# A change to a kernel

A Trainium2 kernel in raw Bass. Each change is traced through the code before it is run; then its result is given, and at the end why.

## The inputs

From the reference program:

~~~python
D_MODEL = 1024
BATCH = 1
SEQ = 256
DEPTH = 2
DEC_BATCH = 8
DEC_SEQ = 8
PAST_LEN = 1024
PAGE_SIZE = 128
H_A = 6
H_B = 6
H_C = 4
N_HEADS_TOT = H_A + H_B + H_C
D_HEAD = D_MODEL // N_HEADS_TOT
D_MIX = N_HEADS_TOT * D_HEAD
D_C = D_HEAD // 2
H_IDX = 8
D_IDX = D_HEAD
TOPK_MAX = 256
DIL_CFG = ((128, 1), (512, 4), (2048, 16))
A_WIN = 2048
N_BUCKETS = 32
MAX_DIST = 128
D_FF = 4 * D_MODEL
Q_BLOCK = 128
DN_ALPHA = (2 * DEPTH) ** 0.25
DN_BETA = (8 * DEPTH) ** -0.25
LN_EPS = 1e-5
PROJ_SIZES = (H_A * D_HEAD, H_A * D_HEAD, H_A * D_HEAD,
              H_B * D_HEAD, H_B * D_HEAD, H_B * D_HEAD,
              H_IDX * D_IDX, D_IDX, H_IDX,
              H_C * 2 * D_C, H_C * 2 * D_C, H_C * 2 * D_C)
N_IN = sum(PROJ_SIZES)
kernel_name = 'hybrid_dilated_dsa_diff_decoder'
~~~

The reference program's inputs, by name, type and shape:

~~~text
x_prompt: float32 [1, 256, 1024]
x_sample: float32 [8, 8, 1024]
cache_a_k: float32 [2, 8, 1024, 6, 64]
cache_a_v: float32 [2, 8, 1024, 6, 64]
cache_b_k: float32 [2, 80, 128, 6, 64]
cache_b_v: float32 [2, 80, 128, 6, 64]
cache_b_ik: float32 [2, 80, 128, 64]
cache_c_k: float32 [2, 80, 128, 4, 2, 32]
cache_c_v: float32 [2, 80, 128, 4, 64]
page_table: int32 [8, 8]
c_prompt: float32 [1, 1024]
c_sample: float32 [8, 1024]
rel_bias: float32 [32, 16]
w_ada_mix: float32 [2, 1024, 3072]
b_ada_mix: float32 [2, 3072]
w_in: float32 [2, 1024, 3656]
lam: float32 [2, 4, 32]
subln_g: float32 [2, 64]
w_o: float32 [2, 1024, 1024]
ln1_g: float32 [2, 1024]
ln1_b: float32 [2, 1024]
w_ada_mlp: float32 [2, 1024, 3072]
b_ada_mlp: float32 [2, 3072]
w_up: float32 [2, 1024, 4096]
w_down: float32 [2, 4096, 1024]
ln2_g: float32 [2, 1024]
ln2_b: float32 [2, 1024]
~~~

## The kernel

This version passes the check below. Parts that the changes do not touch are left out, as marked.

~~~python
import math
from contextlib import ExitStack
import numpy as np
import concourse.bass as bass
from concourse import mybir
F32 = mybir.dt.float32
BF16 = mybir.dt.bfloat16
I32 = mybir.dt.int32
ALU = mybir.AluOpType
ACT = mybir.ActivationFunctionType
AX_X = mybir.AxisListType.X
ds = bass.ds
P = 128
# ... lines 14 to 41 left out
QI, QA, QB, QC, KA, KB, KC, KI, WI = 0, 4, 7, 10, 12, 15, 18, 20, 21
# ... lines 43 to 45 left out
ADA_T, V_T, FEAT_T, WO_T, UP_T, DOWN_T = 24, 8, 20, 8, 32, 32
# ... lines 47 to 50 left out
WO_AT = ADA2_AT + ADA_T
UP_AT = WO_AT + WO_T
DOWN_AT = UP_AT + UP_T
TILES = DOWN_AT + DOWN_T
AT = {"mix": 0, "v": V_AT, "feat": FEAT_AT, "mlp": ADA2_AT, "wo": WO_AT, "up": UP_AT, "down": DOWN_AT}
# ... lines 56 to 66 left out
LATE = [QC + 1, KC + 1, QB, QB + 1, QB + 2, KB, KB + 1, KB + 2]
MADE = INDEXED + [KI, WI] + FEATS + LATE
# ... lines 69 to 89 left out
MID = [[("feat", l, m) for m in LATE] for l in range(DEPTH)]
PLACED_BY_ACT = range(5)
PARTS = {9: 4, 10: 5, 12: 6, 13: 7}
# ... lines 93 to 125 left out
    def __init__(self, sem, per, depth=0, each=1):
        self.sem, self.per, self.each, self.spare = sem, per, each, depth * each
# ... lines 128 to 141 left out
def repeat(ap, n):
    return bass.AP(ap.tensor, ap.offset, [*[list(x) for x in ap.ap], [0, n]])
def program(nc, a, out):
    ctx = ExitStack()
    with ctx:
        def sb(name, shape, dt=F32):
            return ctx.enter_context(nc.sbuf_tensor(name, shape, dt))
        def sem(name):
            return ctx.enter_context(nc.semaphore(name))
# ... lines 151 to 177 left out
        znew = sb("znew", [P, 2 * (TS - NT) + NT])
        ptbuf = sb("ptbuf", [P, 9 * P])
        PT = ptbuf[:, :].rearrange("p (j r) -> p j r", j=9)
        osb = sb("osb", [P, P])
        workbuf = sb("workbuf", [P, 2 * WIDTH])
        work, scores = workbuf[:, 0:WIDTH], workbuf[:, WIDTH:2 * WIDTH]
        low, high = slice(0, TS), slice(TS, P)
        ahead = [x.rearrange("p (k m) -> p k m", k=KD)
                 for m in range(6) for x in (big[:, KD * P * (4 + m):KD * P * (5 + m)],
                                             zT[:, :, :].rearrange("p z t -> p (z t)")[:, KD * P * m:KD * P * (m + 1)])]
        spare = [big[:, FF // P * T + KD * P * m:FF // P * T + KD * P * (m + 1)].rearrange("p (k m) -> p k m", k=KD)
                 for m in range(4)]
        more = [[x[:, KD * P * m:KD * P * (m + 1)].rearrange("p (k m) -> p k m", k=KD) for m in range(4)]
                for x in (big[:, 6 * KD * P:], zT[:, :, :].rearrange("p z t -> p (z t)"))]
        index = [x.rearrange("p (k m) -> p k m", k=KD)
                 for whole in (oT[:, :, :].rearrange("p k t -> p (k t)"), vp[:, :, :].rearrange("p e d -> p (e d)"))
                 for x in (whole[:, 0:KD * P], whole[:, KD * P:2 * KD * P])]
        late_home = {i: x.rearrange("p (k m) -> p k m", k=KD) for i, x in zip(HOMED, (
            wkibuf[:, 0:KD * P], zT[:, QI:QI + 4, :].rearrange("p z t -> p (z t)")[:, 0:KD * P],
            oT[:, 4:8, :].rearrange("p k t -> p (k t)")[:, 0:KD * P]))}
        parts = {m: hT[:, :, :].rearrange("p k t -> p (k t)")[:, 3 * P * i:3 * P * i + 3 * P].rearrange("p (k m) -> p k m", k=3)
                 for i, m in enumerate(PARTS.values())}
        ik = [x[:, 0:PAST].rearrange("p (j w) -> p j w", j=NPG)
              for x in (*(big[:, FF // P * T + PAST * s:FF // P * T + PAST * s + PAST] for s in range(6)),
                        workbuf, ptbuf)]
        sel = sb("sel", [P, WIDTH], BF16)
        ranks = sb("ranks", [P, TOPK_S])
        bound = sb("bound", [P, 2])
        psc = sb("psc", [P, 384])
        psel = sb("psel", [P, 384], BF16)
        adaT = sb("adaT", [P, 2 * DEPTH, 24, NCOND])
        par_all = sb("par_all", [P, DEPTH, NPAR])
        gain = sb("gain", [P, KD, NCOND])
        shift = sb("shift", [P, KD, NCOND])
        sq = sb("sq", [P, 2, T])
        rstd = sb("rstd", [P, T])
        tmp = sq[:, 0, :]
        ident = sb("ident", [P, P])
        ident16 = sb("ident16", [P, P], BF16)
        onesd = sb("onesd", [P, P])
        oneshd = sb("oneshd", [P, P])
        zscale = sb("zscale", [P, NZ])
        cT = sb("cT", [P, KD, NCOND])
        sgm = sb("sgm", [P, KD, NCOND])
        cz = sb("cz", [P, KD, G])
        relb = sb("relb", [34, H])
        relrep = sb("relrep", [34, P])
        rep = sb("rep", [HI, 2 * HI * NT])
        tmask = sb("tmask", [2 * HI * NT, TS])
        selB = sb("selB", [P, NB, G], BF16)
        turnO = sb("turnO", [P, 4 * 2 * NT])
        ismap1 = sb("ismap1", [P, 2])
        epsc = sb("epsc", [P, 1])
        smask = sb("smask", [TS, NT])
        lamb = S[:, 0, 0:DEPTH * 4 * DC].rearrange("p (l a d) -> p l a d", l=DEPTH, a=4)
        lp = S[:, 1, 0:DEPTH * 2 * DC].rearrange("p (e d) -> p e d", d=DC)
        ls = sb("ls", [P, DEPTH * 2])
        cmask = sb("cmask", [P, TP])
        ptab = sb("ptab", [1, NB * NPG], I32)
        wiq = sb("wiq", [P, 2, HI])
        m8 = sb("m8", [P, 2, 8])
        mx = sb("mx", [P, 2, 4])
        nmx = sb("nmx", [P, 2, 4])
        sm = sb("sm", [P, 2, 4])
        rs = sb("rs", [P, 2, 4])
        mxi, nmxi, smi, rsi = (sb(f"{n}i", [P, 4]) for n in ("mx", "nmx", "sm", "rs"))
        psel_at = [TP, 0]
        dist_s = nc.dram_tensor("dist_sample", [REP * H, NDIST], F32, kind="Internal").ap()
        psf = ctx.enter_context(nc.psum_tensor("psf", [P, 8 * 512], F32))
        bank = [psf[:, 512 * i:512 * i + 512] for i in range(8)]
        passed = sem("passed")
        ld_cond = sem("ld_cond")
        ld_begin = sem("ld_begin")
        ld_first = sem("ld_first")
        ld_page = sem("ld_page")
        ld_x = sem("ld_x")
        ld_const = sem("ld_const")
        ld_w = [sem(f"ld_w{s}") for s in range(RING)]
        ld_ahead = [sem(f"ld_ahead{m}") for m in range(6)]
        ld_up = [sem(f"ld_up{m}") for m in range(4)]
# ... lines 258 to 264 stand in the diff
        ld_v = [sem(f"ld_v{s}") for s in range(2)]
        ld_ck = [sem(f"ld_ck{s}") for s in range(2)]
        ld_cv = [sem(f"ld_cv{s}") for s in range(2)]
        ld_dist = sem("ld_dist")
        st_dist = sem("st_dist")
        st_a = sem("st_a")
        st_state = sem("st_state")
        st_y = sem("st_y")
        zeroed = sem("zeroed")
        dist_ps = sem("dist_ps")
        dist_sb = sem("dist_sb")
        rel_again = sem("rel_again")
        sig_exp = sem("sig_exp")
        silu_done = sem("silu_done")
        lam_sum = sem("lam_sum")
        lam_exp = sem("lam_exp")
        tile_used = sem("tile_used")
        ada_row = sem("ada_row")
        ada_tp = sem("ada_tp")
        ada_set = sem("ada_set")
        h_prompt = Signal(sem("h_prompt"), 2 * KD)
        h_sample = Signal(sem("h_sample"), 2 * KD)
        v_set = Signal(sem("v_set"), 8)
        z_ps = Signal(sem("z_ps"), 1)
        z_set = Signal(sem("z_set"), NZ, 2)
        wi_ps = Signal(sem("wi_ps"), 1)
        wi_set = Signal(sem("wi_set"), 1)
        pd_ps = Signal(sem("pd_ps"), 2 * HI)
        pd_relu = Signal(sem("pd_relu"), 2 * HI, 2)
        pd_acc = Signal(sem("pd_acc"), 2 * HI, 4)
        psel_set = Signal(sem("psel_set"), 1)
        qi_set = Signal(sem("qi_set"), 1)
        sn_ps = Signal(sem("sn_ps"), 1)
        sn_relu = Signal(sem("sn_relu"), 1)
        sd_ps = Signal(sem("sd_ps"), PAIRS)
        sd_relu = Signal(sem("sd_relu"), PAIRS, 1)
        sc_ps = Signal(sem("sc_ps"), PAIRS, 2)
        sc_sum = Signal(sem("sc_sum"), 1)
        sc_copied = Signal(sem("sc_copied"), 1)
        sel_set = Signal(sem("sel_set"), 1)
        q_set = Signal(sem("q_set"), UNITS)
        u_s = Signal(sem("u_s"), UNITS, 2, each=4)
        u_logit = Signal(sem("u_logit"), UNITS, 1)
        u_exp = Signal(sem("u_exp"), UNITS)
        u_tp = Signal(sem("u_tp"), UNITS, 1)
        u_tset = Signal(sem("u_tset"), UNITS, 1)
        u_nset = Signal(sem("u_nset"), UNITS)
        u_o = Signal(sem("u_o"), UNITS, 1, each=4)
        u_oset = Signal(sem("u_oset"), UNITS)
        u_ot = Signal(sem("u_ot"), UNITS)
        u_out = Signal(sem("u_out"), UNITS, 1)
        i_s = Signal(sem("i_s"), ITEMS, each=2)
        i_logit = Signal(sem("i_logit"), ITEMS, 1)
        i_exp = Signal(sem("i_exp"), ITEMS)
        i_p = Signal(sem("i_p"), ITEMS)
        i_tp = Signal(sem("i_tp"), ITEMS, 1)
        i_tset = Signal(sem("i_tset"), ITEMS)
        i_o = Signal(sem("i_o"), ITEMS, 1)
        i_out = Signal(sem("i_out"), ITEMS, 1)
        gn_sq = Signal(sem("gn_sq"), 2)
        gn_ps = Signal(sem("gn_ps"), 2)
        gn_std = Signal(sem("gn_std"), 2)
        gn_set = Signal(sem("gn_set"), 2)
        res_set = Signal(sem("res_set"), 2 * KD)
        ln_sq = Signal(sem("ln_sq"), 2 * KD)
        ln_acc = Signal(sem("ln_acc"), 2 * (KD - 1), 2)
        ln_m = Signal(sem("ln_m"), 2)
        ln_mm = Signal(sem("ln_mm"), 2)
        ln_msq = Signal(sem("ln_msq"), 2)
        ln_var = Signal(sem("ln_var"), 2)
        ln_std = Signal(sem("ln_std"), 2)
        ln_n = Signal(sem("ln_n"), 2 * KD)
        ln_x = Signal(sem("ln_x"), 2 * KD, 1)
        index_ps = sem("index_ps")
        late_ps = Signal(sem("late_ps"), len(HOMED))
        part_ps = Signal(sem("part_ps"), len(PARTS))
        part_set = Signal(sem("part_set"), len(PARTS))
        ln_mean = sem("ln_mean")
        ln_less = sem("ln_less")
        ln_y = sem("ln_y")
# ... lines 345 to 398 left out
        def _(sp):
            def load(t):
# ... lines 401 to 404 left out
                k0 = 3 if kind == "wo" and i in parts else 0
                sp.dma_start(ring[:, r % RING, k0:KD].rearrange("p k m -> p (k m)"),
                             a["tiles"][l * TILES + AT[kind] + i, :, P * k0:P * KD]).then_inc(ld_w[r % RING], 16)
            def load_ahead(m):
                kind, l, i = FIRST[RING + m]
                sp.dma_start(ahead[m].rearrange("p k m -> p (k m)"), a["tiles"][l * TILES + AT[kind] + i]
# ... lines 411 to 440 left out
                if n < HA + HB:
                    e, h = n // HA, n % HA
                    at = G * (h // 2) + NT * (h % 2)
                    sp.dma_start(sbias[e][at:at + NT, :],
                                 bass.AP(dist_s.tensor, n * row + NT - 1, [[H * NDIST - 1, NT], [1, L]])).then_inc(ld_dist, 16)
                elif n < HA + HB + 2 * HC:
                    r = n - HA - HB
                    at = 3 * G + r % HC * NT
                    sp.dma_start(sbias[r // HC][at:at + NT, :],
                                 bass.AP(dist_s.tensor, (HA + HB + r // 2) * row + NT - 1, [[H * NDIST - 1, NT], [1, L]])
                                 ).then_inc(ld_dist, 16)
                else:
                    p0 = n - HA - HB - 2 * HC
                    sp.dma_start(pbias[p0:P:P // REP],
                                 bass.AP(dist_s.tensor, DIST0 - P - p0, [[H * NDIST - P // REP, REP], [row, H], [1, TP]])
                                 ).then_inc(ld_dist, 16)
            sp.dma_start(cT[:], a["cond"]).then_inc(ld_cond, 16)
            for t in FIRST[:RING]:
                load(t)
            for m in range(4):
                load_ahead(m)
            sp.dma_start(xT[:], a["x"]).then_inc(ld_x, 16)
            for t in INDEX[0]:
                load(t)
            for m in range(4, 12):
                load_ahead(m)
            for l in range(DEPTH):
                if l:
                    sp.wait_ge(ln_n.sem, ln_n.done(l - 1, 2 * KD - 1))
                sp.dma_start(wkibuf[:], a["wki"][l].rearrange("p k m -> p (k m)")).then_inc(ld_wki, 16)
                if l == 0:
                    sp.wait_ge(ld_page, 16)
                    for b in range(4):
                        load_ik(l, b)
                at, d = None, 0
                for n, t in enumerate(PROJ[l]):
                    load(t)
                    if l == 0 and n == min(BIASES):
                        sp.wait_ge(st_dist, 16 * STORES)
                    if l == 0:
                        for i in BIASES.get(n, []):
                            load_bias(i)
                    if t[0] == "mix" or t[0] == "mlp":
                        continue
                    if d in (2, 3):
                        load_a(l, UNIT[0], 0, d - 2)
                    if d in (4, 5):
                        load_a(l, UNIT[0], 1, d - 4)
                    if d in (6, 7):
                        at = pages(0, CHECKED) if d == 6 else at
                        load_c(l, UNIT[0], at, d - 6)
                    if d in (9, 10):
                        if d == 9:
                            sp.wait_ge(sd_ps.sem, sd_ps.done(l, PAIRS - 1))
                        load_a(l, UNIT[1], 0, d - 9)
                    if d in (11, 12):
                        load_a(l, UNIT[1], 1, d - 11)
                    if d in (13, 14):
                        at = pages(1, CHECKED) if d == 13 else at
                        load_c(l, UNIT[1], at, d - 13)
                    d += 1
                for t in RINGED[l][:RING - 1]:
                    load(t)
                def load_late(i):
                    sp.dma_start(late_home[i].rearrange("p k m -> p (k m)"),
                                 a["tiles"][l * TILES + AT["feat"] + LATE[i]]).then_inc(ld_late[i], 16)
                sp.wait_ge(z_ps.sem, z_ps.done(l, 0))
                load_late(HOMED[0])
                sp.wait_ge(pd_ps.sem, pd_ps.done(l, 2 * HI - 1))
                load_late(HOMED[1])
                if l:
                    sp.wait_ge(index_ps, 4 * l)
                load_late(HOMED[2])
                def load_keys(u, at):
                    if u.second:
                        load_b(l, u, at, 0)
                    else:
                        load_a(l, u, 0, 0, 1)
                        load_c(l, u, at, 0)
                at = pages(2, CHECKED)
# ... lines 521 to 531 stand in the diff
                        sp.wait_ge(u_s.sem, u_s.done(l, u.n + 1))
                        load_keys(after, at)
                    if u.n + RING - 1 < len(RINGED[l]):
                        load(RINGED[l][u.n + RING - 1])
                    sp.wait_ge(u_o.sem, u_o.done(l, u.n))
                    if then.second:
                        load_b(l, then, was, 1)
                    else:
                        load_a(l, then, 1, 0, 1)
                    load_c(l, then, was, 1, range(NPG // 2 if then.second else NPG))
                for t in MIXOUT[l][:RING]:
                    load(t)
                sp.wait_ge(u_o.sem, u_o.done(l, UNITS - 1))
                for m in range(4):
                    sp.dma_start(spare[m].rearrange("p k m -> p (k m)"), a["tiles"][l * TILES + UP_AT + m]
                                 ).then_inc(ld_up[m], 16)
                def load_more(t, j):
                    kind, at, i = t
                    sp.dma_start(more[j][HOUSED[t]].rearrange("p k m -> p (k m)"), a["tiles"][at * TILES + AT[kind] + i]
                                 ).then_inc(ld_more[j], 16)
                for t in MORE[l]:
                    load_more(t, 0)
                for t in MIXOUT[l][RING:] + GAP[l]:
                    load(t)
                d = 4
                for t in MLP[l][4:]:
                    load(t)
                    if t[0] == "up" or t[0] == "down":
                        if d == 8:
                            sp.wait_ge(up_ps.sem, up_ps.done(l, 3))
                        if l + 1 < DEPTH and 8 <= d < 56 and d % 6 == 2:
                            load_ik(l + 1, d // 6 - 1)
                        if d % 2 == 1:
                            copy_cache(l, d // 2 - 2)
                        if d == 28:
                            sp.wait_ge(v_set.sem, v_set.done(l, 7))
                            sp.dma_start(out["vs"][l], vs[0:TS, :]).then_inc(st_state, 16)
                        if d == 30:
                            sp.dma_start(out["vp"][l], vp[:]).then_inc(st_state, 16)
                        if d == 34:
                            sp.wait_ge(z_set.sem, z_set.done(l, NZ - 1))
                            sp.dma_start(out["z"][l], zT[:, KA:KI + 1, :]).then_inc(st_state, 16)
                        if MORE2[l] and d in (53, 55, 56, 57):
                            load_more(MORE2[l][max(0, d - 54)], 1)
                        if l + 1 < DEPTH and d in (48, 50, 52, 54):
                            if d == 52:
                                sp.wait_ge(st_state, 48 * l + 48)
                            m = d // 2 - 24
                            sp.dma_start(index[m].rearrange("p k m -> p (k m)"),
                                         a["tiles"][(l + 1) * TILES + FEAT_AT + INDEXED[m]]).then_inc(ld_index[m], 16)
                        d += 1
                for t in GAP2[l]:
                    load(t)
                for n in range(4 * NB - 2, 4 * NB):
                    copy_cache(l, n)
            for k in range(1, KD, 2):
                if k < 6:
                    sp.wait_ge(ln_x.sem, ln_x.done(DEPTH - 1, KD + k))
                else:
                    sp.wait_ge(ln_y, 2)
                sp.dma_start(out["y"][:, k - 1:k + 1, :], xT[:, k - 1:k + 1, :]).then_inc(st_y, 16)
            sp.wait_ge(st_y, KD // 2 * 16)
            sp.wait_ge(st_a, DEPTH * 4 * NB * 16)
            sp.wait_ge(st_state, 48 * DEPTH)
        @block.gpsimd
        def _(pool):
            pool.memset(cz[:], 0.0)
            pool.drain()
            pool.sem_inc(zeroed, 1)
            pool.memset(epsc[:], EPS)
            for t in (qs, qi, wall, sel, selB, turnO, znew, *sbias):
                pool.memset(t[:], 0.0)
            pool.drain()
            pool.sem_inc(zeroed, 1)
            def modulate_sample(scale, add, k):
                hs = hT[:, k, TP:T].rearrange("p (b t) -> p b t", t=NT)
                pool.tensor_tensor(hs, xT[:, k, TP:T].rearrange("p (b t) -> p b t", t=NT),
                                   repeat(scale[:, k, 1:NCOND], NT), ALU.mult)
                pool.drain()
                pool.tensor_tensor(hs, hs, repeat(add[:, k, 1:NCOND], NT), ALU.add).then_inc(h_sample.sem, 1)
# ... lines 612 to 620 left out
            for l in range(DEPTH):
# ... lines 622 to 635 left out
                for u in UNIT:
# ... lines 637 to 639 left out
                    for half in range(2):
                        q = slice(64 * half, 64 * half + 64)
                        first = qs[q, u.s, NT * half:NT * half + NT]
                        pool.tensor_copy(bass.AP(first.tensor, first.offset, [list(first.ap[0]), [G, 3], [1, NT]]),
# ... lines 644 to 654 left out
        def _(act):
# ... lines 656 to 692 left out
            for l in range(DEPTH):
                if l:
                    act.wait_ge(st_state, 48 * l)
                def feature(m, ps):
                    if l and m in INDEXED:
                        act.wait_ge(index_ps, 4 * l - 4 + INDEXED.index(m) + 1)
                    elif m in LATE and LATE.index(m) in HOMED:
                        act.wait_ge(late_ps.sem, late_ps.done(l, HOMED.index(LATE.index(m))))
# ... lines 701 to 765 left out
                feature(LATE[0], late_bank(0))
# ... lines 767 to 802 left out
                def place_outputs(u):
                    act.wait_ge(u_ot.sem, u_ot.done(l, u.n))
                    t0 = TP + NT * u.b
                    for half in range(2):
                        q = slice(64 * half, 64 * half + 64)
                        first = bank[3][q, P + NT * half:P + NT * half + NT]
                        ins = act.activation(oT[q, u.o:u.o + 4, t0:t0 + NT],
                                             bass.AP(first.tensor, first.offset, [list(first.ap[0]), [2 * NT, 4], [1, NT]]),
# ... lines 811 to 816 left out
                for u in UNIT:
# ... lines 818 to 834 left out
                    if u.n + 1 < len(LATE):
                        feature(LATE[u.n + 1], late_bank(u.n + 1))
# ... lines 837 to 893 left out
        def _(pe):
# ... lines 895 to 966 left out
            for l in range(DEPTH):
# ... lines 968 to 973 left out
                else:
                    for m in range(4):
                        pe.wait_ge(ld_index[m], 16 * l)
                    for k in range(KD):
# ... lines 978 to 980 left out
                        for m in range(4):
                            ins = pe.matmul(in_bank(m)[:, 0:T], index[m][:, k, :], hT[:, k, :], start=k == 0, stop=k == KD - 1)
# ... lines 983 to 1092 left out
                    pe.sem_inc(passed, 1)
                    z0 = TS - NT - NT * u.b
                    for j in range(NPG // 2, NPG):
                        pe.transpose(bank[3 + j // 4][:, P * (j % 4):P * (j % 4) + P], S[:, 0, P * j:P * j + P], ident[:])
                    pe.transpose(bank[2][0:TS, 256:384], znew[:, z0:z0 + TS], ident[:])
                def turn_near(u):
                    if u.n:
                        pe.wait_ge(u_out.sem, u_out.free(l, u.n))
                    else:
                        pe.wait_ge(z_set.sem, z_set.done(l, MADE_AT[LATE[0]]))
                    pe.sem_inc(passed, 1)
                    for j in range(NPG // 2):
                        ins = pe.transpose(bank[3 + j // 4][:, P * (j % 4):P * (j % 4) + P], S[:, 0, P * j:P * j + P], ident[:])
                    ins.then_inc(u_tp.sem, 1)
                def values(u):
                    pe.wait_ge(u_tset.sem, u_tset.done(l, u.n))
                    values_wait(u)
                    for j in range(NPG + 1):
                        for c in range(4):
                            if j < NPG:
                                lhs = PT[:, j, G * c:G * c + G]
                                rhs = v_in[u.s][:, j, P * c:P * c + P] if c < 3 else cv_in[u.s][:, j, :]
                            else:
                                v0 = u.v + P * c if c < 3 else u.vc
                                lhs, rhs = PT[0:TS, j, G * c:G * c + G], vs[0:TS, v0:v0 + P]
                            ins = pe.matmul(bank[3][G * c:G * c + G, 0:P], lhs, rhs, start=j == 0, stop=j == NPG)
                            if j == NPG:
                                ins.then_inc(u_o.sem, 1)
                def turn_out(u):
                    pe.wait_ge(u_oset.sem, u_oset.done(l, u.n))
                    pe.matmul(bank[3][:, P:P + 64], osb[:], turnO[:], start=True, stop=True).then_inc(u_ot.sem, 1)
                def item_logits(n):
                    qt, g, w, maps = item(n)
                    pe.wait_ge(i_logit.sem, i_logit.free(l, n))
                    for i, at in enumerate(PARTS):
                        if n == SLOTS[at][0] + 1:
                            pe.wait_ge(part_set.sem, part_set.done(l, i))
                    if n < len(LATE):
                        pe.wait_ge(z_set.sem, z_set.done(l, MADE_AT[LATE[n]]))
                    for m in range(maps):
                        if m == 2:
                            pe.drain()
                        dst = bank[5 + m % 2][:, w * (m // 2):w * (m // 2) + w]
                        if g < 6:
                            q, cq, ck = slice(64 * m, 64 * m + 64), (QA, QB)[g // 3] + g % 3, (KA, KB)[g // 3] + g % 3
                        else:
                            q, cq, ck = slice(32 * m, 32 * m + 32), QC + g - 6, KC + g - 6
                        topk = 3 <= g < 6
                        if topk and m == 0:
                            pe.wait_ge(psel_set.sem, psel_set.done(l, 0))
                        ins = pe.matmul(dst, zT[q, cq, P * qt:P * qt + P], zT[q, ck, 0:w], start=True, stop=not topk)
                        if topk:
                            ins = pe.matmul(dst, ident16[:], psel[:, psel_at[qt]:psel_at[qt] + w], start=False, stop=True)
                        if m >= maps - 2:
                            ins.then_inc(i_s.sem, 1)
                def item_turn(n):
                    qt, g, w, maps = item(n)
                    pe.wait_ge(i_p.sem, i_p.done(l, n))
                    pe.wait_ge(i_out.sem, i_out.free(l, n))
                    for kt in range(w // P):
                        for e in range(2):
                            m = e if g < 6 else 2 * e
                            ins = pe.transpose(bank[7][:, 2 * P * kt + P * e:2 * P * kt + P * e + P],
                                               S[:, 1, w * m + P * kt:w * m + P * kt + P], ident[:])
                    ins.then_inc(i_tp.sem, 1)
                def item_outputs(n):
                    qt, g, w, maps = item(n)
                    pe.wait_ge(i_tset.sem, i_tset.done(l, n))
                    for kt in range(w // P):
                        for e in range(2):
                            ins = pe.matmul(bank[7][64 * e:64 * e + 64, P * e:P * e + P],
                                            vp[:, kt, P * g + 64 * e:P * g + 64 * e + 64],
                                            PTi[:, 2 * P * kt + P * e:2 * P * kt + P * e + P], start=kt == 0,
                                            stop=kt == w // P - 1)
                    ins.then_inc(i_o.sem, 1)
                def mix_out(m, *ks):
                    s = slot_of(MIXOUT[l][m])
                    for k in ks:
                        ins = pe.matmul(wo_bank(m)[:, 0:T], ring[:, s, k, :], oT[:, AT_O[k], :],
                                        start=k == (3 if m in parts else 0), stop=k == KD - 1)
# ... lines 1173 to 1179 stand in the diff
                def part_of_late(i, ks):
                    if i in HOMED:
                        pe.wait_ge(ld_late[i], 16 * l + 16)
                        tile = late_home[i]
                    else:
                        tile = ring[:, slot_of(MID[l][i])]
                    for k in ks:
                        ins = pe.matmul(late_bank(i)[:, 0:T], tile[:, k, :], hT[:, k, :], start=k == 0, stop=k == KD - 1)
                    return ins
                def head_sums(c):
                    pe.wait_ge(gn_sq.sem, gn_sq.done(l, c))
                    pe.matmul(gn_bank(c)[:, 0:T], oneshd[:], sq[:, c, :], start=True, stop=True).then_inc(gn_ps.sem, 1)
                turned, made = turned if l else None, 0
                for t in PROJ[l]:
                    kind, _, i = t
                    if kind == "mix" or kind == "mlp":
                        n = ada_tile(t)
                        turned = n if n is not None else turned
                        continue
                    if kind == "feat":
                        if made == 0 and l == 0:
                            pe.wait_ge(dist_sb, 3)
                        if made == 1:
                            pe.wait_ge(z_set.sem, z_set.done(l, MADE_AT[WI]))
                        elif made:
                            pe.wait_ge(z_set.sem, z_set.done(l, MADE_AT[FEATS[made - 2]]))
                        chunk(t, feat_bank(made), hT)
                    else:
                        g, s = i // 4, i % 4
                        if i == 0:
                            pe.wait_ge(z_set.sem, z_set.done(l, MADE_AT[FEATS[-1]]))
                            pe.wait_ge(sc_copied.sem, sc_copied.done(l, 0))
                        if i == 4:
                            pe.wait_ge(pd_relu.sem, pd_relu.done(l, 2 * HI - 1))
                            pe.wait_ge(v_set.sem, v_set.done(l, 3))
                        slot = slot_of(t)
                        for kk in range(2):
                            first, last = s + kk == 0, s == 3 and kk == 1
                            for h in range(2):
                                pe.matmul(bank[7][TS * h:TS * h + TS, 0:256], hT[:, 2 * s + kk, TP:T],
                                          wide(ring[:, slot], kk)[:, 256 * h:256 * h + 256], start=first, stop=last)
                        for kk in range(2):
                            first, last = s + kk == 0, s == 3 and kk == 1
                            for tt in range(2):
                                ins = pe.matmul(bank[v_bank(g, tt)], hT[:, 2 * s + kk, P * tt:P * tt + P],
                                                wide(ring[:, slot], kk), start=first, stop=last)
                        ins.then_inc(tile_used, 1)
                    beside(made)
                    made += 1
                    if turned is not None:
                        ada_turn(turned)
                        turned = None
                    if kind == "v" and i == V_T - 2:
                        logits(UNIT[0])
                chunk(MID[l][0], late_bank(0), hT)
                for u in UNIT[:-1]:
                    slots = SLOTS[u.n]
                    turn_far(u)
                    if u.n < NB:
                        turn_near(u)
                    elif len(SLOTS[u.n - 1]) == 1:
                        turn_out(UNIT[u.n - 1])
                    logits(UNIT[u.n + 1])
                    if slots[0]:
                        item_turn(slots[0] - 1)
                    item_logits(slots[0])
                    values(u)
                    if slots[0]:
                        item_outputs(slots[0] - 1)
                    if u.n in PARTS:
                        part_out(u.n)
                    if u.n + 1 < len(LATE):
                        pe.wait_ge(i_logit.sem, i_logit.done(l, slots[0]))
                        i = u.n + 1
                        part_of_late(i, range(KD // 2))
                        turn_out(u)
                        part_of_late(i, range(KD // 2, KD)).then_inc(late_ps.sem if i in HOMED else tile_used, 1)
                    elif u.n + 1 < NB or len(slots) > 1:
                        turn_out(u)
                    for k in slots[1:]:
# ... lines 1260 to 1270 left out
                values(u)
# ... lines 1272 to 1286 left out
                for m in range(4, KD):
                    pe.wait_ge(res_set.sem, res_set.done(l, m - 4))
                    mix_out(m, *range(3 if m in parts else 0, KD)).then_inc(tile_used, 1)
# ... lines 1290 to 1339 left out
        def _(dve):
# ... lines 1341 to 1379 left out
            dve.tensor_copy(relrep[:].rearrange("k (r h) -> k r h", h=H),
                            bass.AP(relb[:].tensor, relb[:].offset, [list(relb[:].ap[0]), [0, P // H], [1, H]])
# ... lines 1382 to 1411 left out
            def residual(l, j, m):
# ... lines 1413 to 1415 left out
                if j == 0 and m in parts:
# ... lines 1417 to 1493 left out
            def rank():
                other, holds, n = work[:, 0:TOPK_S], work[:, TOPK_S:2 * TOPK_S], TOPK_S
                for half, its in ((low, high), (high, low)):
                    last = ranks[its, n - 1:n]
                    dve.tensor_copy(other[half, :], bass.AP(last.tensor, last.offset, [list(last.ap[0]), [-1, n]]))
# ... lines 1499 to 1522 left out
            for l in range(DEPTH):
# ... lines 1524 to 1527 left out
                for e in range(2):
# ... lines 1529 to 1531 left out
                    ins = dve.tensor_tensor(
                        bass.AP(first.tensor, first.offset, [list(first.ap[0]), [TS + 2 * NT, PAIRS], [1, NT]]),
# ... lines 1534 to 1596 left out
                def place_outputs(u):
                    dve.wait_ge(u_ot.sem, u_ot.done(l, u.n))
                    t0 = TP + NT * u.b
                    for half in range(2):
                        q = slice(64 * half, 64 * half + 64)
                        first = bank[3][q, P + NT * half:P + NT * half + NT]
                        ins = dve.tensor_copy(oT[q, u.o:u.o + 4, t0:t0 + NT],
                                              bass.AP(first.tensor, first.offset, [list(first.ap[0]), [2 * NT, 4], [1, NT]]))
# ... lines 1605 to 1670 left out
                for u in UNIT[:-1]:
# ... lines 1672 to 1681 left out
                    if n + 1 >= len(LATE):
                        item_out(slots[0] - 1)
                        item_scale(slots[0])
                        if n in PARTS:
                            part_residual(list(PARTS).index(n), PARTS[n])
# ... lines 1687 to 1803 left out
def kernel(**inputs):
# ... lines 1805 to 1814 left out
    tiles, wki = [], []
    for l in range(DEPTH):
        part = {n: v["w_in"][l][:, at[n]:at[n] + s] for n, s in zip(names, sizes)}
        tiles += [wide(v["w_ada_mix"][l]),
# ... lines 1819 to 1836 left out
    arrays = {
        "x": xs.reshape(T, KD, P).transpose(2, 1, 0), "cond": cond.reshape(NCOND, KD, P).transpose(2, 1, 0),
        "rel_bias": v["rel_bias"], "lam": v["lam"].reshape(1, -1), "page_table": v["page_table"].reshape(1, -1),
        "params": params, "tiles": np.concatenate(tiles), "wki": np.stack(wki),
# ... lines 1841 to 1876 left out
~~~

## The check

Each version is built for the chip and then run in the instruction-level simulator with its race detector on. The run must end, and the outputs must be finite and agree with the reference within bounds. A version can fail by a data race, a semaphore race, a deadlock, NaN or inf, wrong values, a read of memory that it has not written, or a refusal by the build. The simulator fills memory that was never written with NaN and refuses most reads of bytes that still belong to an earlier tile.

## Change 1, to the kernel above

~~~diff
--- before.py
+++ after.py
@@ -258,7 +258,7 @@
         ld_index = [sem(f"ld_index{m}") for m in range(4)]
         ld_wki = sem("ld_wki")
         ld_more = [sem(f"ld_more{j}") for j in range(2)]
-        ld_parts = sem("ld_parts")
+        ld_parts = {m: sem(f"ld_parts{m}") for m in PARTS.values()}
         ld_late = {i: sem(f"ld_late{i}") for i in HOMED}
         ld_ik = [sem(f"ld_ik{b}") for b in range(NB)]
         ld_k = [sem(f"ld_k{s}") for s in range(2)]
@@ -521,11 +521,11 @@
                 sp.wait_ge(u_s.sem, u_s.done(l, 0))
                 load_keys(UNIT[2], at)
                 for u in UNIT[:-2]:
-                    if u.n == len(LATE) - 1:
+                    if u.n + 1 in PARTS:
                         sp.wait_ge(tile_used, used(MID[l][-1]))
-                        for m in PARTS.values():
-                            sp.dma_start(parts[m].rearrange("p k m -> p (k m)"),
-                                         a["tiles"][l * TILES + WO_AT + m, :, 0:3 * P]).then_inc(ld_parts, 16)
+                        m = PARTS[u.n + 1]
+                        sp.dma_start(parts[m].rearrange("p k m -> p (k m)"),
+                                     a["tiles"][l * TILES + WO_AT + m, :, 0:3 * P]).then_inc(ld_parts[m], 16)
                     then, after = UNIT[u.n + 2], UNIT[u.n + 3] if u.n + 3 < UNITS else None
                     at, was = pages(after.b, CHECKED) if after else None, at
                     if after:
@@ -1173,7 +1173,7 @@
                     return ins
                 def part_out(n):
                     pe.wait_ge(i_logit.sem, i_logit.done(l, SLOTS[n][0]))
-                    pe.wait_ge(ld_parts, 16 * len(PARTS) * (l + 1))
+                    pe.wait_ge(ld_parts[PARTS[n]], 16 * l + 16)
                     for k in range(3):
                         ins = pe.matmul(bank[5][:, 0:T], parts[PARTS[n]][:, k, :], oT[:, AT_O[k], :], start=k == 0, stop=k == 2)
                     ins.then_inc(part_ps.sem, 1)
~~~

### Trace

1. The diff, hunk by hunk.
 - Hunk 1: the single semaphore `ld_parts` becomes a dict of four, keyed by `PARTS.values()` = 4, 5, 6, 7.
 - Hunk 2: the four loads into `parts[m]` (hT columns 3*P*i to 3*P*i+3*P, i = 0..3) move from one trip, `u.n == len(LATE) - 1`, to four trips, `u.n + 1 in PARTS`. Each increments its own semaphore by 16.
 - Hunk 3: `part_out(n)` waits on `ld_parts[PARTS[n]]` at `16 * l + 16`, where it waited on 64*(l+1).

2. Trip numbers. `LATE` has 8 entries, so the old trip was u.n = 7. `PARTS = {9: 4, 10: 5, 12: 6, 13: 7}`, so the new trips are u.n = 8 (m=4), 9 (m=5), 11 (m=6), 12 (m=7). The loop is `for u in UNIT[:-2]`. `part_out` runs in `UNIT[:-1]` at u.n = 9, 10, 12, 13, so UNITS is at least 15 if 13 is in `UNIT[:-1]`. With D = NB units per group and the `second` flag, UNITS is 16 for NB = 8, and `UNIT[:-2]` covers 0..13. All four trips occur.

3. Names. The comprehension `{m: sem(f"ld_parts{m}") for m in PARTS.values()}` calls `sem` inside `program`, as `ld_late` does. Names ld_parts4..7 are distinct. Four semaphores replace one, a growth of three. Counting the declarations: about 50 single or listed loads and stores, roughly 70 signals, some 20 others, under the 256 the Trainium skill gives per NeuronCore in its overview, of which some are reserved. The loop variable `m` in the SP program is assigned anew; `d // 2 - 24` and `range(4)` later reassign it before use.

4. Does each load come after the last read of hT? The wait kept is `sp.wait_ge(tile_used, used(MID[l][-1]))`. The load at u.n = 8 passes it first, and later trips repeat the same threshold, already met. `part_of_late(7, ...)` at u.n = 6 is the last late feature; `LATE[7]` = KB+2. Its increment goes to `tile_used` if index 7 is not in HOMED, the same as before. Moving the load later cannot uncover a write-after-read in hT.

5. Who else touches those hT bytes later? hT columns 0 to 1536 of KD*T are rewritten by the norm after the residual needing `wo`. `part_out(13)` reads the last part before that, and its load must complete first. Loads now issue later but each is awaited by its reader.

6. Could the new placement close a cycle? SP at trip u.n = 8 issues m=4 before `sp.wait_ge(u_s.sem, u_s.done(l, 9))`. PE at unit 9 runs `logits(UNIT[10])`, `values(9)`, then `part_out(9)`. SP trip 8's first wait, before the DMA, is only tile_used, met after unit 6. To reach trip 8, SP must finish trip 7, whose last waits are `u_s.done(l, 8)` and `u_o.done(l, 7)`: PE work of units up to 7. Hence m=4 issues without PE's part 9. For m=5 at trip 9: SP finishes trip 8 with `u_o.done(l, 8)`, made by `values(8)`. PE part_out(10) follows values(10). For trip 11: `u_o.done(l, 10)`, before part_out(12). For trip 12: `u_o.done(l, 11)`, before part_out(13). Each predecessor precedes the consumer in PE order; no cycle.

7. Does some other waiter need the old early wait? After the old trip 7, the `tile_used` wait also held back loads of trip 7: `load_keys(UNIT[10])`, `load_b`, `load_c`. Ring loads carry their own wait inside `load` (lines 401 to 404, left out), and key loads wait on u_s and u_o. At trip 7 `u_s.done(l, 8)` comes from `logits(UNIT[8])` in PE unit 7, after unit 6's late matmul was issued; PE matmuls complete in program order per the Trainium skill's TensorE page. So nothing was guarded by it alone on that trip.

8. Semaphore arithmetic. In layer 0 each gets 16, wait 16; in layer 1 it reaches 32, wait 32. Is layer 1's increment ordered against layer 0's wait? The layer 1 DMA waits on `tile_used` of `MID[1][-1]`, which PE raises long after its layer 0 `part_out`. So only one DMA per semaphore is in flight. Previously four shared one total of 64, also full-count. DMA counts need the full 16, which holds.

9. Other users of `ld_parts`: printed lines show none; `wo` loads use k0 = 3 with `ld_w`. `part_residual` awaits `part_ps`, unchanged. Does layer 0's other waiting cover SP's observation of `ld_parts`? The final SP waits never named it.

10. Weighing: the riskiest access is the DMA into `parts[4]` over hT at trip 8, closed by the retained `tile_used` wait; its read is closed by `ld_parts[4]` at 16*l+16. The forecast is a pass, with small residual doubt on the elided helpers.

Verdict before the run: it passes the check (chance of passing: 93 in 100).

### Result

The version passed the check. It also gave the right result on a Trainium2 chip.

## Why change 1 passed

A near version failed with a semaphore race:

~~~text
SemaphoreRace: SP (I-1583) increments semaphore 128:ld_parts from 16 to 32 and is not ordered after PE (I-9881)'s wait for it >= 16, which can be met by SP (I-1485) (incremented it to 16) and also by this update: on hardware the wait may pass after either.
~~~

From that version to this one:

~~~diff
--- before.py
+++ after.py
@@ -259,5 +259,5 @@
         ld_wki = sem("ld_wki")
         ld_more = [sem(f"ld_more{j}") for j in range(2)]
-        ld_parts = sem("ld_parts")
+        ld_parts = {m: sem(f"ld_parts{m}") for m in PARTS.values()}
         ld_late = {i: sem(f"ld_late{i}") for i in HOMED}
         ld_ik = [sem(f"ld_ik{b}") for b in range(NB)]
@@ -526,5 +526,5 @@
                         m = PARTS[u.n + 1]
                         sp.dma_start(parts[m].rearrange("p k m -> p (k m)"),
-                                     a["tiles"][l * TILES + WO_AT + m, :, 0:3 * P]).then_inc(ld_parts, 16)
+                                     a["tiles"][l * TILES + WO_AT + m, :, 0:3 * P]).then_inc(ld_parts[m], 16)
                     then, after = UNIT[u.n + 2], UNIT[u.n + 3] if u.n + 3 < UNITS else None
                     at, was = pages(after.b, CHECKED) if after else None, at
@@ -1174,5 +1174,5 @@
                 def part_out(n):
                     pe.wait_ge(i_logit.sem, i_logit.done(l, SLOTS[n][0]))
-                    pe.wait_ge(ld_parts, 16 * (len(PARTS) * l + list(PARTS).index(n) + 1))
+                    pe.wait_ge(ld_parts[PARTS[n]], 16 * l + 16)
                     for k in range(3):
                         ins = pe.matmul(bank[5][:, 0:T], parts[PARTS[n]][:, k, :], oT[:, AT_O[k], :], start=k == 0, stop=k == 2)
~~~

The easiest place to break is `part_out(9)`. It must read `parts[4]` only after that tile's own DMA has landed, while SP runs on to later tiles. SP issues the `m=5` load in trip 9, after `u_o.done(l, 8)` from trip 8. PE reaches `part_out(9)` only after `values(9)`, so nothing makes that load follow PE's wait, and SP does not wait for the `m=4` load to land before it issues the `m=5` load.

In the near version both loads incremented one `ld_parts`, and layer 0's first wait was `16 * (len(PARTS) * l + list(PARTS).index(n) + 1)` = 16. The message shows I-1485 taking the semaphore to 16 and I-1583 taking it from 16 to 32, with I-9881 waiting for 16. These are layer 0's `m=4` load, its `m=5` load and the wait of `part_out(9)`: the first two increments in SP's issue order and the only wait for 16.

The DMA page gives the rule: two DMAs in flight on one semaphore can together fill a count before the first has landed, so each in-flight buffer needs its own. Here `ld_parts[m]` with `ld_parts[PARTS[n]], 16 * l + 16` gives each buffer one increment per layer. Layer 1's load waits on `used(MID[l][-1])`, raised by PE after its layer 0 waits.

The kernel before the change shared the semaphore but waited for `16 * len(PARTS) * (l + 1)`, all four loads, so no subset could satisfy it.

The trace in hindsight. The forecast was right. Step 8 decided it: one DMA per semaphore in flight, with thresholds 16 and 32, and layer 1's increment behind PE's layer 0 waits. Step 6 supplies the issue order and rules out a cycle. It does not say that this same order makes a shared semaphore unsafe under staggered waits.

Step 3 rested on a rough tally: 56 `Signal` lines are printed against its "roughly 70", with some declarations possibly left out. The successful build settles that doubt. Step 2's 16 units, step 4's membership of `HOMED`, step 5's rewriting of hT, step 7's ring waits and step 9's wait of `part_residual` on `part_ps` rested on left-out lines. The pass raises no objection to them in the simulator, and the chip gave the right result.

To carry over. When a batch of DMA loads is spread out so that each consumer waits for its own part, check whether a later load can be in flight both before an earlier wait passes and before the loads which that wait counts have landed. If it can, a shared semaphore with stepped thresholds does not identify which load landed, while one semaphore per buffer does.
